# Reordering the three split-precision matmuls per contraction step, and moving the point inside a chunk where deferred transposed words are written back

A Trainium2 kernel in Tile, reviewed for correctness before it was run.

## The reference

~~~python
import math
import jax, jax.numpy as jnp
from jax import lax
import numpy as np
D_MODEL = 2048
BATCH = 1
SEQ = 256
DEPTH = 1
RNN_WIDTH = D_MODEL
RNN_BLOCKS = 16
RNN_BLOCK = RNN_WIDTH // RNN_BLOCKS
CONV_WIDTH = 4
RG_C = 8.0
HEAD_DIM = 128
ATTN_HEADS = D_MODEL // HEAD_DIM
KV_HEADS = 4
GROUPS = ATTN_HEADS // KV_HEADS
Q_WIDTH = ATTN_HEADS * HEAD_DIM
KV_WIDTH = KV_HEADS * HEAD_DIM
IDX_HEADS = 16
IDX_DIM = 64
IDX_Q_WIDTH = IDX_HEADS * IDX_DIM
TOPK_MAX = 256
Q_BLOCK = 128
NUM_BUCKETS = 32
MAX_DISTANCE = 128
D_FF = 5504
RMS_EPS = 1e-6
IN_SPLITS = (RNN_WIDTH, RNN_WIDTH, Q_WIDTH, KV_WIDTH, KV_WIDTH, IDX_Q_WIDTH, IDX_DIM, IDX_HEADS, D_MODEL, D_MODEL)
N_IN = 2 * RNN_WIDTH + Q_WIDTH + 2 * KV_WIDTH + IDX_Q_WIDTH + IDX_DIM + IDX_HEADS + 2 * D_MODEL
kernel_name = "hybrid_rglru_dsa_macaron"
def rms_norm(x, g):
    xf = x.astype(jnp.float32)
    y = xf * lax.rsqrt(jnp.mean(xf * xf, axis=-1, keepdims=True) + RMS_EPS)
    return (y * g.astype(jnp.float32)).astype(x.dtype)
def swiglu(x, w_gate, w_up, w_down):
    return (jax.nn.silu(x @ w_gate) * (x @ w_up)) @ w_down
def causal_depthwise_conv(x, w, b):
    s = x.shape[1]
    xp = jnp.pad(x, ((0, 0), (CONV_WIDTH - 1, 0), (0, 0)))
    y = b
    for k in range(CONV_WIDTH):
        y = y + xp[:, k:k + s] * w[k]
    return y
def rg_lru(x, w_a, b_a, w_x, b_x, lam):
    bsz, s, w = x.shape
    xb = x.reshape(bsz, s, RNN_BLOCKS, RNN_BLOCK)
    r = jax.nn.sigmoid(jnp.einsum('bsnc,ncd->bsnd', xb, w_a).reshape(bsz, s, w) + b_a).astype(jnp.float32)
    i = jax.nn.sigmoid(jnp.einsum('bsnc,ncd->bsnd', xb, w_x).reshape(bsz, s, w) + b_x).astype(jnp.float32)
    log_a = -RG_C * r * jax.nn.softplus(-lam.astype(jnp.float32))
    a = jnp.exp(log_a)
    mult = jnp.sqrt(-jnp.expm1(2.0 * log_a))
    u = mult * (i * x.astype(jnp.float32))
    def combine(left, right):
        a_l, b_l = left
        a_r, b_r = right
        return a_l * a_r, a_r * b_l + b_r
    _, h = lax.associative_scan(combine, (a, u), axis=1)
    return h.astype(x.dtype)
def t5_causal_bucket(rel):
    n = jnp.maximum(rel, 0)
    max_exact = NUM_BUCKETS // 2
    nf = jnp.maximum(n, 1).astype(jnp.float32)
    large = max_exact + (jnp.log(nf / max_exact) / math.log(MAX_DISTANCE / max_exact)
                         * (NUM_BUCKETS - max_exact)).astype(jnp.int32)
    large = jnp.minimum(large, NUM_BUCKETS - 1)
    return jnp.where(n < max_exact, n, large)
def dsa_attention(q, k, v, iq, ik, iw, rel_bias):
    bsz, s, _ = q.shape
    k_top = min(TOPK_MAX, s // 4)
    nb = s // Q_BLOCK
    k = k.reshape(bsz, s, KV_HEADS, HEAD_DIM)
    v = v.reshape(bsz, s, KV_HEADS, HEAD_DIM)
    q_blk = jnp.moveaxis(q.reshape(bsz, nb, Q_BLOCK, KV_HEADS, GROUPS, HEAD_DIM), 1, 0)
    iq_blk = jnp.moveaxis(iq.reshape(bsz, nb, Q_BLOCK, IDX_HEADS, IDX_DIM), 1, 0)
    iw_blk = jnp.moveaxis((iw * (IDX_HEADS ** -0.5)).reshape(bsz, nb, Q_BLOCK, IDX_HEADS), 1, 0)
    pos_blk = jnp.arange(s, dtype=jnp.int32).reshape(nb, Q_BLOCK)
    key_pos = jnp.arange(s, dtype=jnp.int32)
    scale = HEAD_DIM ** -0.5
    idx_scale = IDX_DIM ** -0.5
    def block_fn(args):
        qb, iqb, iwb, pos = args
        dots = jnp.einsum('bqhd,bsd->bqhs', iqb, ik).astype(jnp.float32) * idx_scale
        scores = jnp.einsum('bqhs,bqh->bqs', jax.nn.relu(dots), iwb.astype(jnp.float32))
        causal = key_pos[None, None, :] <= pos[None, :, None]
        scores = jnp.where(causal, scores, -jnp.inf)
        _, idx = lax.top_k(scores, k_top)
        kg = jax.vmap(lambda kb, ib: kb[ib])(k, idx)
        vg = jax.vmap(lambda vb, ib: vb[ib])(v, idx)
        logits = jnp.einsum('bqhgd,bqshd->bqhgs', qb, kg).astype(jnp.float32) * scale
        rel = pos[None, :, None] - idx
        bias = rel_bias[t5_causal_bucket(rel)].astype(jnp.float32)
        bias = jnp.transpose(bias.reshape(bsz, Q_BLOCK, k_top, KV_HEADS, GROUPS), (0, 1, 3, 4, 2))
        valid = (rel >= 0)[:, :, None, None, :]
        logits = jnp.where(valid, logits + bias, jnp.finfo(jnp.float32).min)
        p = jax.nn.softmax(logits, axis=-1).astype(vg.dtype)
        out = jnp.einsum('bqhgs,bqshd->bqhgd', p, vg)
        return out.reshape(bsz, Q_BLOCK, Q_WIDTH)
    outs = lax.map(block_fn, (q_blk, iq_blk, iw_blk, pos_blk))
    return jnp.moveaxis(outs, 0, 1).reshape(bsz, s, Q_WIDTH)
def hybrid_mixer(h, w_in, conv_w, conv_b, rg_w_a, rg_b_a, rg_w_x, rg_b_x, rg_lambda,
                 rel_bias, w_proj_rnn, w_proj_attn, w_out):
    proj = h @ w_in
    split_pts = [int(p) for p in np.cumsum(IN_SPLITS)[:-1]]
    rx, rgate, q, k, v, iq, ik, iw, g_rnn, g_attn = jnp.split(proj, split_pts, axis=-1)
    xc = causal_depthwise_conv(rx, conv_w, conv_b)
    y_rnn = rg_lru(xc, rg_w_a, rg_b_a, rg_w_x, rg_b_x, rg_lambda) * jax.nn.gelu(rgate)
    y_attn = dsa_attention(q, k, v, iq, ik, iw, rel_bias)
    merged = (jax.nn.sigmoid(g_rnn) * (y_rnn @ w_proj_rnn)
              + jax.nn.sigmoid(g_attn) * (y_attn @ w_proj_attn))
    return merged @ w_out
def setup_inputs(seed: int = 0) -> dict:
    key = jax.random.key(seed)
    ks = jax.random.split(key, 24)
    f32 = jnp.float32
    def nrm(k, shape, fan_in):
        return jax.random.normal(k, shape, f32) * (fan_in ** -0.5)
    def gain(k, shape):
        return 1.0 + 0.02 * jax.random.normal(k, shape, f32)
    u = jax.random.uniform(ks[13], (DEPTH, RNN_WIDTH), f32, 0.9, 0.999)
    a_base = u ** (1.0 / RG_C)
    rg_lambda = jnp.log(a_base) - jnp.log1p(-a_base)
    return {
        "x": jax.random.normal(ks[0], (BATCH, SEQ, D_MODEL), f32),
        "ffn1_norm": gain(ks[1], (DEPTH, D_MODEL)),
        "ffn1_w_gate": nrm(ks[2], (DEPTH, D_MODEL, D_FF), D_MODEL),
        "ffn1_w_up": nrm(ks[3], (DEPTH, D_MODEL, D_FF), D_MODEL),
        "ffn1_w_down": nrm(ks[4], (DEPTH, D_FF, D_MODEL), D_FF),
        "mix_norm": gain(ks[5], (DEPTH, D_MODEL)),
        "w_in": nrm(ks[6], (DEPTH, D_MODEL, N_IN), D_MODEL),
        "conv_w": nrm(ks[7], (DEPTH, CONV_WIDTH, RNN_WIDTH), CONV_WIDTH),
        "conv_b": 0.01 * jax.random.normal(ks[8], (DEPTH, RNN_WIDTH), f32),
        "rg_w_a": nrm(ks[9], (DEPTH, RNN_BLOCKS, RNN_BLOCK, RNN_BLOCK), RNN_BLOCK),
        "rg_b_a": 0.01 * jax.random.normal(ks[10], (DEPTH, RNN_WIDTH), f32),
        "rg_w_x": nrm(ks[11], (DEPTH, RNN_BLOCKS, RNN_BLOCK, RNN_BLOCK), RNN_BLOCK),
        "rg_b_x": 0.01 * jax.random.normal(ks[12], (DEPTH, RNN_WIDTH), f32),
        "rg_lambda": rg_lambda,
        "rel_bias": 0.5 * jax.random.normal(ks[14], (NUM_BUCKETS, ATTN_HEADS), f32),
        "w_proj_rnn": nrm(ks[15], (DEPTH, RNN_WIDTH, D_MODEL), RNN_WIDTH),
        "w_proj_attn": nrm(ks[16], (DEPTH, Q_WIDTH, D_MODEL), Q_WIDTH),
        "w_out": nrm(ks[17], (DEPTH, D_MODEL, D_MODEL), D_MODEL),
        "ffn2_norm": gain(ks[18], (DEPTH, D_MODEL)),
        "ffn2_w_gate": nrm(ks[19], (DEPTH, D_MODEL, D_FF), D_MODEL),
        "ffn2_w_up": nrm(ks[20], (DEPTH, D_MODEL, D_FF), D_MODEL),
        "ffn2_w_down": nrm(ks[21], (DEPTH, D_FF, D_MODEL), D_FF),
        "final_norm": gain(ks[22], (D_MODEL,)),
    }
def reference(x, ffn1_norm, ffn1_w_gate, ffn1_w_up, ffn1_w_down, mix_norm, w_in, conv_w, conv_b,
              rg_w_a, rg_b_a, rg_w_x, rg_b_x, rg_lambda, rel_bias, w_proj_rnn, w_proj_attn, w_out,
              ffn2_norm, ffn2_w_gate, ffn2_w_up, ffn2_w_down, final_norm):
    for l in range(DEPTH):
        x = x + 0.5 * swiglu(rms_norm(x, ffn1_norm[l]), ffn1_w_gate[l], ffn1_w_up[l], ffn1_w_down[l])
        x = x + hybrid_mixer(rms_norm(x, mix_norm[l]), w_in[l], conv_w[l], conv_b[l],
                             rg_w_a[l], rg_b_a[l], rg_w_x[l], rg_b_x[l], rg_lambda[l],
                             rel_bias, w_proj_rnn[l], w_proj_attn[l], w_out[l])
        x = x + 0.5 * swiglu(rms_norm(x, ffn2_norm[l]), ffn2_w_gate[l], ffn2_w_up[l], ffn2_w_down[l])
    return rms_norm(x, final_norm)
_drawn_inputs = setup_inputs
def setup_inputs(seed=0):
    import zlib
    import numpy as np
    out = dict(_drawn_inputs(seed))
    spreads = {}
    factors = {'ffn1_norm': 4.319,
     'mix_norm': 3.5,
     'conv_b': 4.41,
     'rg_b_a': 58.002,
     'rg_b_x': 47.651,
     'ffn2_norm': 7.378,
     'final_norm': 8.006}
    for name, (base, spread) in spreads.items():
        noise = np.random.default_rng([zlib.crc32(name.encode()), seed]).standard_normal(out[name].shape)
        drawn = base * np.exp(spread * noise) if base else spread * noise
        out[name] = __import__('jax').numpy.asarray(drawn.astype(out[name].dtype))
    for name, factor in factors.items():
        out[name] = (out[name] * factor).astype(out[name].dtype)
    return out
~~~

## The kernel before

This version passed the check below.

~~~python
import itertools
import math
from contextlib import ExitStack
import numpy as np
import concourse.bass as bass
import concourse.tile as tile
from concourse import mybir
from concourse._compat import with_exitstack
F32 = mybir.dt.float32
F32R = mybir.dt.float32r
U16 = mybir.dt.uint16
AF = mybir.ActivationFunctionType
ALU = mybir.AluOpType
PSUM = bass.MemoryType.PSUM
DRAM = bass.MemoryType.DRAM
P = 128
D = 2048
S = 256
KT = D // P
DFF = 5504
NF = DFF // P
HEADS = 16
KVH = 4
GROUP = HEADS // KVH
IDXH = 16
TOPK = 64
CONV = 4
NBUCKET = 32
MAXDIST = 128
EPS = 1e-6
SCALE = P ** -0.5
IDX_SCALE = (IDXH ** -0.5) * (64 ** -0.5)
G = 8
T2 = 9
SOON = 7
AFTER = 11
IDLE = 8
BIG = 1e30
LOWEST = -3.0e38
C = 4 * P
NC = D // C
KW = (80 + KVH * P) // 2
WHOLE = DFF // C * C
TAKEN = -3.4e38
@with_exitstack
def hybrid_layer(ctx: ExitStack, tc: tile.TileContext, a, out):
    nc = tc.nc
    V, A, T, GP = nc.vector, nc.scalar, nc.tensor, nc.gpsimd
    const = ctx.enter_context(tc.tile_pool(name="const", bufs=1))
    hlp = ctx.enter_context(tc.tile_pool(name="hlp", bufs=4))
    big = ctx.enter_context(tc.tile_pool(name="big", bufs=1))
    wraw = ctx.enter_context(tc.tile_pool(name="wraw", bufs=3))
    wsp = ctx.enter_context(tc.tile_pool(name="wsp", bufs=3))
    tmp = ctx.enter_context(tc.tile_pool(name="tmp", bufs=2))
    dram = ctx.enter_context(tc.tile_pool(name="dram", bufs=1, space=DRAM))
    mm = ctx.enter_context(tc.tile_pool(name="mm", bufs=5, space=PSUM))
    aux = ctx.enter_context(tc.tile_pool(name="aux", bufs=3, space=PSUM))
    def t2(name, width=2 * S):
        return tmp.tile([P, 2 * S], F32, name=name, tag="t2", bufs=T2)[:, :width]
    def split(hi, lo, src, scale=None):
        if scale is None:
            A.activation(hi, src, AF.Copy)
            V.tensor_tensor(lo, src, hi.bitcast(F32), op=ALU.subtract)
        else:
            A.activation(hi, src, AF.Copy, scale=scale)
            V.scalar_tensor_tensor(lo, src, scale, hi.bitcast(F32), op0=ALU.mult, op1=ALU.subtract)
    class Stream:
        def __init__(self, src, width=P, rest=None):
            self.ahead, self.left = [], []
            self.loads = [(src, i, width) for i in range(src.shape[0])]
            if rest is not None:
                self.loads += [(rest, i, rest.shape[2] // 2) for i in range(rest.shape[0])]
        def load(self, parts=1, queues=None):
            src, at, width = self.loads.pop(0)
            raw = wraw.tile([P, G * P], F32, name="raw")
            n = src.shape[2] // parts
            for i in range(parts):
                (queues[i] if queues else nc.sync).dma_start(raw[:, i * n:(i + 1) * n], src[at, :, i * n:(i + 1) * n])
            self.ahead.append((raw, n, parts, width))
        def pop(self):
            if not self.left:
                if not self.ahead:
                    self.load()
                raw, n, parts, width = self.ahead.pop(0)
                hi = wsp.tile([P, G * P], F32R, name="whi")
                lo = wsp.tile([P, G * P], F32R, name="wlo")
                for i in range(0, parts * n, n):
                    split(hi[:, i:i + n], lo[:, i:i + n], raw[:, i:i + n])
                self.left = [(hi[:, i:i + width], lo[:, i:i + width]) for i in range(0, parts * n, width)]
            return self.left.pop(0)
    def psum():
        return mm.tile([P, 2 * S], F32, name="mm")
    soon, later = [], []
    def settle(todo):
        while todo:
            todo.pop(0)()
    def wide(ps, w, k0, k1, kts, xs, apart=0):
        def half(t, k, hi, lo):
            x, o = xs(k), ps[t][:, :hi.shape[1]]
            xh, xl = x[:, t * P:(t + 1) * P], x[:, S + t * P:S + (t + 1) * P]
            T.matmul(o, xh, hi, start=(k == 0), stop=False)
            T.matmul(o, xh, lo, start=False, stop=False)
            T.matmul(o, xl, hi, start=False, stop=(k == kts - 1))
        for k in range(k0, k1 - apart):
            parts = w.pop()
            for t in range(2):
                half(t, k, *parts)
            if k == SOON:
                settle(soon)
            if k == AFTER:
                settle(later)
        rest = [(k, w.pop()) for k in range(k1 - apart, k1)]
        for t in range(2):
            for k, parts in rest:
                half(t, k, *parts)
    def chunk(w, kts, xs, apart=0, each=None, ps=None):
        ps = (psum(), psum()) if ps is None else ps
        step = kts if each is None else 4
        for k in range(0, kts, step):
            wide(ps, w, k, k + step, kts, xs, apart if k + step == kts else 0)
            if each is not None:
                each()
        return ps
    def crossed(src, dst=None, tiles=4, into=None):
        n = tiles * P
        planes = []
        for t in range(2):
            pl = t2("pl").bitcast(U16)[:, :2 * n]
            V.tensor_copy(pl.rearrange("p (h c) -> p h c", h=2), src(t).bitcast(U16).rearrange("p (c h) -> p h c", h=2))
            tr = t2("tr").bitcast(U16)[:, :2 * n]
            nc.sync.dma_start(tr.rearrange("p (b s) -> p b s", s=P), pl, transpose=True)
            planes.append(tr)
        def words():
            for t, tr in enumerate(planes):
                w = t2("ht", n).rearrange("p (i s) -> p i s", s=P) if into is None else into(t)
                V.tensor_copy(w.bitcast(U16).rearrange("p i (s h) -> p i s h", h=2),
                              tr.rearrange("p (h i s) -> p i s h", h=2, s=P))
                if dst is not None:
                    dst(t, w)
        later.append(words)
    def turned(src, dst, tiles=4):
        for i in range(0, tiles, 2):
            n = min(2, tiles - i)
            pt = aux.tile([P, 2 * S], F32, name="aux")
            for j in range(n):
                for t in range(2):
                    T.transpose(pt[:, j * S + t * P:j * S + (t + 1) * P], src(t, i + j), ident)
            dst(i, n, pt.rearrange("p (j s) -> p j s", j=2)[:, :n, :])
    def whole(hl):
        return lambda k: hl[:, k, :]
    def held(ps):
        z = tmp.tile([P, 1], F32, name="zero")
        V.tensor_scalar(z, ps[:, :1], 0.0, 0.0, op0=ALU.is_gt, op1=ALU.mult)
        return z
    class Norm:
        def __init__(self, name):
            self.name = name + "r"
            self.parts = const.tile([P, NC, 2], F32, name=name)
        def add(self, t, c, x):
            A.activation(t2("sq"), x, AF.Square, accum_out=self.parts[:, c, t:t + 1])
        def sums(self):
            n = const.tile([P, 6], F32, name=self.name)
            v, s, r = n[:, 0:2], n[:, 2:4], n[:, 4:6]
            q = self.parts
            V.tensor_tensor(q[:, 0:2, :], q[:, 0:2, :], q[:, 2:4, :], op=ALU.add)
            V.tensor_tensor(v, q[:, 0, :], q[:, 1, :], op=ALU.add)
            V.tensor_scalar(v, v, 1.0 / D, EPS, op0=ALU.mult, op1=ALU.add)
            self.r = self.root(v, s, r)
        def most(self):
            q = self.parts
            V.tensor_tensor(q[:, 0, :], q[:, 0, :], q[:, 1, :], op=ALU.add)
            V.scalar_tensor_tensor(q[:, 0, :], q[:, 0, :], D * EPS, q[:, 2, :], op0=ALU.add, op1=ALU.add)
            A.activation(q[:, 1, :], q[:, 0, :], AF.Sqrt)
        def rest(self, t):
            n = tmp.tile([P, 4], F32, name="nr")
            v, s, r = n[:, 0:1], n[:, 1:2], n[:, 2:3]
            q = self.parts
            V.tensor_scalar(v, q[:, NC - 1, t:t + 1], q[:, 0, t:t + 1], 1.0 / D, op0=ALU.add, op1=ALU.mult)
            return self.root(v, s, r)
        def root(self, v, s, r):
            A.activation(s, v, AF.Sqrt)
            V.reciprocal(r, s)
            V.tensor_tensor(s, r, r, op=ALU.mult)
            V.scalar_tensor_tensor(s, s, -0.5, v, op0=ALU.mult, op1=ALU.mult)
            V.scalar_tensor_tensor(r, s, 1.5, r, op0=ALU.add, op1=ALU.mult)
            return r
    def hl_tile(name, dtype=F32R, shape=(P, KT, 2 * S)):
        return hlp.tile(list(shape), dtype, name=name, tag="hl")
    ones = const.tile([P, P], F32, name="ones")
    GP.memset(ones, 1.0)
    warm = const.tile([P, 1], F32, name="warm")
    A.activation(warm, ones[:, :1], AF.Copy)
    idle = aux.tile([P, 2 * S], F32, name="aux")
    for _ in range(IDLE):
        T.matmul(idle[:, :P], ones, ones, start=True, stop=True)
    vecs = const.tile([P, 7, KT], F32, name="vecs")
    G1, GM, G2, CB, BA, BX, LAM = (vecs[:, i, :] for i in range(7))
    def ffn(wg, wu, wd, xhl, norm, finish, opening=None, early=None):
        hs = []
        xs = whole(xhl)
        for j in range(0, NF, 4):
            if j % KT == 0:
                hs.append(hl_tile("h"))
            if j == 0:
                pg, pu = (psum(), psum()), (psum(), psum())
                for k in range(0, KT, 2):
                    if opening is not None:
                        opening(k)
                    wide(pg, wg, k, k + 2, KT, xs)
                    wide(pu, wu, k, k + 2, KT, xs)
                first = lambda pg=pg, pu=pu: hidden(0, 4, pg, pu, wu, xs, norm, hs[0])
                if opening is None:
                    norm.sums()
                    first()
                continue
            if j == 4 and opening is not None:
                pg = chunk(wg, KT, xs, each=opened(first), ps=(psum(), aux.tile([P, 2 * S], F32, name="aux")))
            else:
                pg = chunk(wg, KT, xs)
            hidden(j, min(4, NF - j), pg, None, wu, xs, norm, hs[-1])
            if early is not None and j in (4, 8):
                early(j, pg[0])
        for c in range(NC):
            finish(c, chunk(wd, NF, lambda k: hs[k // KT][:, k % KT, :], 4 * (c == NC - 1)))
    def hidden(j, tiles, pg, pu, wu, xs, norm, hl):
        n = tiles * P
        h = [t2("h"), t2("h")]
        for t in range(2):
            A.activation(h[t][:, :n], pg[t][:, :n], AF.Silu, scale=norm.r[:, t:t + 1])
        if pu is None:
            pu = chunk(wu, KT, xs)
        for t in range(2):
            V.scalar_tensor_tensor(h[t][:, :n], pu[t][:, :n], norm.r[:, t:t + 1], h[t][:, :n],
                                   op0=ALU.mult, op1=ALU.mult)
        def parts(t, w):
            o = hl[:, j % KT:j % KT + tiles, :]
            split(o[:, :, t * P:(t + 1) * P], o[:, :, S + t * P:S + (t + 1) * P], w)
        crossed(lambda t: h[t][:, :n], parts, tiles)
    def spread(hl, c, t, gains):
        split(hl[:, c, :S], hl[:, c, S:], t, scale=gains[:, c:c + 1])
    def feed(hl, c, x, gains):
        def half(t, w):
            for i in range(4):
                n = 4 * c + i
                split(hl[:, n, t * P:(t + 1) * P], hl[:, n, S + t * P:S + (t + 1) * P], w[:, i, :],
                      scale=gains[:, n:n + 1])
        def both(i, n, pt):
            for j in range(n):
                spread(hl, 4 * c + i + j, pt[:, j, :], gains)
        if c < NC - 1:
            crossed(x, half)
        else:
            soon.append(lambda: turned(lambda t, i: x(t)[:, i * P:(i + 1) * P], both))
    WG1, WU1 = Stream(a["wg1"], C, a["wg1b"]), Stream(a["wu1"], C, a["wu1b"])
    WD1 = Stream(a["wd1"], C)
    xr = hl_tile("xr", F32, (P, 32, S))
    xt = big.tile([P, 2, D], F32, name="xt", tag="f16")
    def load_x(k):
        nc.sync.dma_start(xr[:, k:k + 2, :], a["x"][:, k:k + 2, :])
    for k in range(2):
        nc.sync.dma_start(xr[:, k, :], a["x"][:, k, :])
    A.dma_start(G1, a["vecs"][:, 0, :])
    WG1.load(2, (A, A))
    WU1.load(2)
    load_x(2)
    WG1.load()
    ident = const.tile([P, P], F32, name="ident")
    cw = const.tile([P, KT, CONV], F32, name="cw")
    CM = const.tile([P, S], F32, name="CM")
    rb = const.tile([NBUCKET, HEADS], F32, name="rb")
    n1 = Norm("n1")
    x1hl = hl_tile("x1hl")
    def opening1(k):
        if k == 0:
            hi = x1hl[:, 0, :S]
            V.tensor_scalar(hi, xr[:, 0, :], G1[:, :1], None, op0=ALU.mult)
            V.scalar_tensor_tensor(x1hl[:, 0, S:], xr[:, 0, :], G1[:, :1], hi.bitcast(F32),
                                   op0=ALU.mult, op1=ALU.subtract)
            parts = WG1.pop()
            WG1.left.insert(0, parts)
        for c in range(max(k, 1), k + 2):
            spread(x1hl, c, xr[:, c, :], G1)
        if k + 4 < KT:
            load_x(k + 4)
    def rows1(c):
        cs = slice(c * C, (c + 1) * C)
        nc.sync.dma_start(xt[:, :, cs], a["x_rows"][:, :, cs])
    def squares1(c):
        for t in range(2):
            n1.add(t, c, xt[:, t, c * C:(c + 1) * C])
    def opened(hidden):
        nc.sync.dma_start(vecs[:, 1:, :], a["vecs"][:, 1:, :])
        nc.sync.dma_start(ident, a["ident"])
        nc.sync.dma_start(rb, a["rel_bias"])
        rows1(0)
        def half():
            rows1(2)
            rows1(3)
            squares1(0)
        def most():
            nc.sync.dma_start(cw, a["conv_w"])
            nc.sync.dma_start(CM, a["causal"])
            squares1(1)
            squares1(2)
        def full():
            squares1(3)
            n1.sums()
            hidden()
        rows1(1)
        steps = [half, most, full, lambda: None]
        return lambda: steps.pop(0)()
    n2 = Norm("n2")
    x1d = dram.tile([NC, 2, P, C], F32, name="x1d")
    x2hl = None
    def finish1(c, ps):
        nonlocal x2hl
        if c == 0:
            x2hl = hl_tile("x2hl")
        xn = [t2("xn"), t2("xn")]
        for t in range(2):
            V.scalar_tensor_tensor(xn[t], ps[t], 0.5, xt[:, t, c * C:(c + 1) * C], op0=ALU.mult, op1=ALU.add)
            n2.add(t, c, xn[t])
            nc.gpsimd.dma_start(x1d[c, t], xn[t])
        feed(x2hl, c, lambda t: xn[t], GM)
    hb = const.tile([P, 4, KT], F32, name="hb")
    SP2, SN4 = hb[:, 2, :], hb[:, 3, :]
    toep = dram.tile([HEADS, 3 * P], F32, name="toep")
    bk = None
    def prepare(j, after):
        nonlocal bk
        if j == 8:
            pu = aux.tile([P, 2 * S], F32, name="aux")
            T.matmul(pu[:HEADS, :3 * P], rb, bk[:NBUCKET], start=True, stop=True)
            u = t2("u", 3 * P)
            V.tensor_copy(u[:HEADS], pu[:HEADS, :3 * P])
            nc.scalar.dma_start(toep, u[:HEADS])
            return
        bk = t2("bk", 3 * P)
        nc.gpsimd.dma_start(bk[:NBUCKET], a["buckets"])
        z = held(after)
        st = const.tile([P, 6, KT], F32, name="st")
        neg, e, q_, s_, s2, ac = (st[:, i, :] for i in range(6))
        V.tensor_scalar(neg, LAM, -1.0, z, op0=ALU.mult, op1=ALU.add)
        V.tensor_tensor(e, LAM, neg, op=ALU.max)
        A.activation(e, e, AF.Tanh, scale=1.0 / 16.0)
        V.tensor_scalar(q_, e, 1.0, None, op0=ALU.add)
        V.reciprocal(q_, q_)
        V.tensor_scalar(e, e, -1.0, 1.0, op0=ALU.mult, op1=ALU.add)
        V.tensor_tensor(e, e, q_, op=ALU.mult)
        for _ in range(3):
            V.tensor_tensor(e, e, e, op=ALU.mult)
        V.tensor_scalar(q_, e, 2.0, None, op0=ALU.add)
        V.reciprocal(q_, q_)
        V.tensor_tensor(s_, e, q_, op=ALU.mult)
        V.tensor_tensor(s2, s_, s_, op=ALU.mult)
        V.tensor_scalar(ac, s2, 1.0 / 19.0, None, op0=ALU.mult)
        for k in range(17, 1, -2):
            V.scalar_tensor_tensor(ac, ac, 1.0 / k, s2, op0=ALU.add, op1=ALU.mult)
        V.scalar_tensor_tensor(ac, ac, 1.0, s_, op0=ALU.add, op1=ALU.mult)
        V.tensor_scalar(neg, neg, 0.0, 2.0, op0=ALU.max, op1=ALU.mult)
        V.scalar_tensor_tensor(SP2, ac, 4.0, neg, op0=ALU.mult, op1=ALU.add)
        V.tensor_scalar(SN4, SP2, -2.0, None, op0=ALU.mult)
        V.tensor_scalar(hb[:, 0, :], BA, 0.5, z, op0=ALU.mult, op1=ALU.add)
        V.tensor_scalar(hb[:, 1, :], BX, 0.5, z, op0=ALU.mult, op1=ALU.add)
    ffn(WG1, WU1, WD1, x1hl, n1, finish1, opening=opening1, early=prepare)
    xs2 = whole(x2hl)
    misc = hl_tile("misc", F32, (P, 32, S))
    qT = hl_tile("qT", F32, (P, 32, S))
    yat = hl_tile("yat")
    Q = qT[:, :KT, :]
    TB = qT[:, KT:, :]
    IQ = misc[:, 0:8, :]
    K = misc[:, 8:12, :]
    SCORE, TOP = misc[:, 12, :], [misc[:, 13, :], misc[:, 14, :]]
    VT = misc[:, 16:20, :].rearrange("p a b -> p (a b)").rearrange("p (t v) -> p t v", t=2)
    VS = misc[:, 16:20, :].rearrange("p a b -> p (a b)").rearrange("p (t g d) -> p t g d", t=2, g=KVH)
    IK = misc[:, 20, :]
    pT = misc[:, 21:27, :].rearrange("p a b -> p (a b)").rearrange("p (b h q) -> p b h q", b=3, h=GROUP)
    RL = misc[:, 21:27, :].rearrange("p (i k) s -> p i k s", k=2)
    LT = misc[:, 0:8, :].rearrange("p (i k) s -> p i (k s)", k=2)
    MK = misc[:, 27:29, :].rearrange("p a b -> p (a b)")
    CN = misc[:, 30, :]
    SC = misc[:, 31, :]
    r2 = None
    def scaled(ps, t, n=C, func=AF.Copy):
        x = t2("x", n)
        A.activation(x, ps[t][:, :n], func, scale=r2[:, t:t + 1])
        return x
    def across(ps, tile, i, func=AF.Copy):
        x = [scaled(ps, t, func=func) for t in range(2)]
        crossed(lambda t: x[t], into=lambda t: tile[:, i:i + 4, t * P:(t + 1) * P])
    tasks = []
    def work(n):
        for _ in range(min(n, len(tasks))):
            tasks.pop(0)()
    def paced(*counts):
        left = list(counts)
        return lambda: work(left.pop(0))
    def biases(i):
        rows = toep[2 * i:2 * i + 2]
        nc.sync.dma_start(TB[:, 2 * i:2 * i + 2, :],
                          bass.AP(tensor=rows.tensor, offset=rows.offset + 1,
                                  ap=[[1, P], list(rows.ap[0]), [1, S]]))
    tasks += [lambda i=i: biases(i) for i in range(8)]
    W = Stream(a["w_iq"], C)
    for c in range(2):
        ps = chunk(W, KT, xs2, each=paced(1, 1, 1, 1))
        if c == 0:
            n2.sums()
            r2 = n2.r
            rh = const.tile([P, 2], F32, name="rh")
            V.tensor_scalar(rh, r2, 0.5, None, op0=ALU.mult)
            rq = const.tile([P, 2], F32, name="rq")
            V.tensor_scalar(rq, r2, SCALE, None, op0=ALU.mult)
        across(ps, IQ, 4 * c)
    W = Stream(a["w_ik"], KW)
    IW = const.tile([P, 32], F32, name="IW")
    kx = [t2("kx"), t2("kx")]
    ps = chunk(W, KT, xs2)
    for t in range(2):
        r = r2[:, t:t + 1]
        V.tensor_scalar(IW[:, t * 16:(t + 1) * 16], ps[t][:, 64:80], r, IDX_SCALE, op0=ALU.mult, op1=ALU.mult)
        ik = t2("ik", P)
        for i in range(2):
            A.activation(ik[:, i * 64:(i + 1) * 64], ps[t][:, :64], AF.Copy, scale=r)
        A.activation(kx[t][:, :KW - 80], ps[t][:, 80:KW], AF.Copy, scale=r)
        def key(t=t, ik=ik):
            pt = aux.tile([P, 2 * S], F32, name="aux")
            T.transpose(pt[:, :P], ik, ident)
            A.activation(IK[:, t * P:(t + 1) * P], pt[:, :P], AF.Copy)
        tasks.append(key)
    V.tensor_scalar(CN, CM, -1.0, -LOWEST, op0=ALU.add, op1=ALU.mult)
    def indexer(qt):
        n = P * (qt + 1)
        acc = SC[:, :n]
        for t in range(0, 8, 2):
            pair = []
            for par in range(2):
                ps = aux.tile([P, 2 * S], F32, name="aux")
                for k in range(2):
                    rows = slice(64 * par, 64 * par + 64)
                    T.matmul(ps[:, k * S:k * S + n], IQ[rows, t + k, qt * P:(qt + 1) * P], IK[rows, :n],
                             start=True, stop=True)
                rl = RL[:, (t + par) % 3]
                A.activation(rl[:, :, :n], ps.rearrange("p (k s) -> p k s", k=2)[:, :, :n], AF.Relu)
                pair.append(rl)
            for h in range(4):
                head = 2 * t + h
                w = IW[:, qt * 16 + head:qt * 16 + head + 1]
                rl = pair[h % 2][:, h // 2, :n]
                if head == 0:
                    V.tensor_scalar(acc, rl, w, None, op0=ALU.mult)
                else:
                    V.scalar_tensor_tensor(acc, rl, w, acc, op0=ALU.mult, op1=ALU.add)
            yield
        c = CM[:, S - n:]
        sc = SCORE
        V.tensor_tensor(sc[:, :n], acc, c, op=ALU.mult)
        V.tensor_tensor(sc[:, :n], sc[:, :n], CN[:, S - n:], op=ALU.add)
        cur = sc
        for i in range(TOPK // 8):
            m8 = tmp.tile([P, 8], F32, name="m8")
            V.max(m8, cur[:, :n])
            nxt = TOP[i % 2]
            V.match_replace(nxt[:, :n], m8, cur[:, :n], TAKEN)
            cur = nxt
            if i % 2:
                yield
        m = MK[:, qt * P:qt * P + n]
        V.tensor_tensor(m, cur[:, :n], sc[:, :n], op=ALU.not_equal)
        V.tensor_tensor(m, m, c, op=ALU.mult)
        V.tensor_scalar(m, m, -1.0, BIG, op0=ALU.add, op1=ALU.mult)
        yield
    steps = itertools.chain(indexer(0), indexer(1))
    tasks += [lambda: next(steps, None) for _ in range(18)]
    ps = chunk(W, KT, xs2, each=paced(2, 1, 1, 1))
    for t in range(2):
        A.activation(kx[t][:, KW - 80:], ps[t][:, :KW], AF.Copy, scale=r2[:, t:t + 1])
    crossed(lambda t: kx[t], into=lambda t: K[:, :, t * P:(t + 1) * P])
    pv = chunk(Stream(a["w_v"], C), KT, xs2, each=paced(2, 2, 2, 2))
    for t in range(2):
        A.activation(VT[:, t, :], pv[t], AF.Copy, scale=r2[:, t:t + 1])
    halves = ((0, slice(0, P)), (1, slice(P, P + S)))
    def back(row):
        n = row.shape[1]
        return bass.AP(tensor=row.tensor, offset=row.offset + n - 1, ap=[list(row.ap[0]), [-1, n]])
    def logits(h):
        g = h // GROUP
        ps = aux.tile([P, 2 * S], F32, name="aux")
        T.matmul(ps[:, :P], Q[:, h, :P], K[:, g, :P], start=True, stop=True)
        T.matmul(ps[:, P:P + S], Q[:, h, P:], K[:, g, :], start=True, stop=True)
        tm = LT[:, h % 2, :P + S]
        GP.tensor_tensor(tm[:, :P], back(TB[:, h, :P]), MK[:, :P], op=ALU.add)
        GP.tensor_tensor(tm[:, P:], back(TB[:, h, :]), MK[:, P:P + S], op=ALU.add)
        lg = LT[:, 2 + h % 2, :P + S]
        sm = tmp.tile([P, 8], F32, name="sm")
        for qt, sl in halves:
            V.tensor_tensor_reduce(lg[:, sl], ps[:, sl], tm[:, sl], scale=1.0, scalar=TAKEN,
                                   op0=ALU.add, op1=ALU.max, accum_out=sm[:, qt:qt + 1])
        V.tensor_scalar(sm[:, 2:4], sm[:, 0:2], -1.0, None, op0=ALU.mult)
        for qt, sl in halves:
            A.activation(lg[:, sl], lg[:, sl], AF.Exp, bias=sm[:, 2 + qt:3 + qt],
                         accum_out=sm[:, 4 + qt:5 + qt])
        V.reciprocal(sm[:, 6:8], sm[:, 4:6])
        for qt, sl in halves:
            V.tensor_scalar(lg[:, sl], lg[:, sl], sm[:, 6 + qt:7 + qt], None, op0=ALU.mult)
        return lg
    def transposed(h, lg):
        pt = aux.tile([P, 2 * S], F32, name="aux")
        for b in range(3):
            T.transpose(pt[:, b * P:(b + 1) * P], lg[:, b * P:(b + 1) * P], ident)
        A.activation(pT[:, :, h % GROUP, :], pt[:, :3 * P].rearrange("p (b q) -> p b q", b=3), AF.Copy)
    def values(g):
        for qt in range(2):
            po = aux.tile([P, 2 * S], F32, name="aux")
            if qt == 0:
                T.matmul(po, VS[:, 0, g, :], pT[:, 0], start=True, stop=True)
            else:
                T.matmul(po, VS[:, 0, g, :], pT[:, 1], start=True, stop=False)
                T.matmul(po, VS[:, 1, g, :], pT[:, 2], start=False, stop=True)
            pv = po.rearrange("p (h q) -> p h q", h=GROUP)
            hs = slice(g * GROUP, (g + 1) * GROUP)
            split(yat[:, hs, qt * P:(qt + 1) * P], yat[:, hs, S + qt * P:S + (qt + 1) * P], pv)
    def attention():
        before = None
        for h in range(HEADS + 1):
            lg = logits(h) if h < HEADS else None
            if h:
                transposed(h - 1, before)
                if h % GROUP == 0:
                    values(h // GROUP - 1)
            before = lg
            yield
    attend = attention()
    tasks += [lambda: next(attend) for _ in range(HEADS + 1)]
    W = Stream(a["w_q"], C)
    for c, pace in enumerate(((2, 2, 2, 0), (0, 0, 2, 1), (1, 1, 1, 1), (1, 1, 1, 1))):
        ps = chunk(W, KT, xs2, each=paced(*pace))
        x = [t2("x"), t2("x")]
        for t in range(2):
            A.activation(x[t], ps[t], AF.Copy, scale=rq[:, t:t + 1])
        crossed(lambda t, x=x: x[t], into=lambda t, c=c: Q[:, 4 * c:4 * c + 4, t * P:(t + 1) * P])
    def gate(ps, t):
        g = t2("gt")
        A.activation(g, ps[t], AF.Tanh, scale=rh[:, t:t + 1])
        return g
    gad = dram.tile([NC, 2, P, C], F32, name="gad")
    mad = dram.tile([NC, 2, P, C], F32, name="mad")
    WGA, WPA = Stream(a["w_ga"], C), Stream(a["w_pa"], C)
    W = Stream(a["w_rx"], C)
    rgt = TAU = XI = None
    hst = big.tile([P, KT, S], F32, name="hst", tag="f16")
    was = {}
    def conv(n):
        was[n] = wa = tmp.tile([P, 2, P], F32, name="wa", bufs=3)
        nc.sync.dma_start(wa[:, 0, :], a["rg_w_a"][n])
        nc.sync.dma_start(wa[:, 1, :], a["rg_w_x"][n])
        x, xc = TAU[:, n, :], XI[:, n, :]
        A.activation(xc, x, AF.Identity, scale=cw[:, n, CONV - 1:CONV], bias=CB[:, n:n + 1])
        for k in range(1, CONV):
            V.scalar_tensor_tensor(xc[:, k:], x[:, :S - k], cw[:, n, CONV - 1 - k:CONV - k], xc[:, k:],
                                   op0=ALU.mult, op1=ALU.add)
    def gates(n):
        wa = was.pop(n)
        t, y, xi = TAU[:, n, :], hst[:, n, :], XI[:, n, :]
        pg = aux.tile([P, 2 * S], F32, name="aux")
        T.matmul(pg[:, :S], wa[:, 0, :], xi, start=True, stop=True)
        T.matmul(pg[:, S:], wa[:, 1, :], xi, start=True, stop=True)
        ta = t2("ta").rearrange("p (k s) -> p k s", k=2)
        for k in range(2):
            A.activation(ta[:, k, :], pg[:, k * S:(k + 1) * S], AF.Tanh, scale=0.5, bias=hb[:, k, n:n + 1])
        A.activation(t, ta[:, 0, :], AF.Tanh, scale=SP2[:, n:n + 1], bias=SP2[:, n:n + 1])
        A.activation(y, ta[:, 0, :], AF.Exp, scale=SN4[:, n:n + 1], bias=SN4[:, n:n + 1])
        A.activation(y, y, AF.Copy, scale=0.5, bias=0.5)
        V.scalar_tensor_tensor(xi, ta[:, 1, :], 1.0, xi, op0=ALU.add, op1=ALU.mult)
        q = t2("q", S)
        V.scalar_tensor_tensor(q, t, 1.0, y, op0=ALU.add, op1=ALU.mult)
        V.scalar_tensor_tensor(y, q, 2.0, y, op0=ALU.subtract, op1=ALU.mult)
    scanned = 0
    def scan(n):
        nonlocal scanned
        z = held(known)
        if n % 4 == 0:
            A.activation(TAU[:, n:n + 4, :], TAU[:, n:n + 4, :], AF.Sqrt, bias=z)
        t, y, xi = TAU[:, n, :], hst[:, n, :], XI[:, n, :]
        V.scalar_tensor_tensor(xi, xi, z, t, op0=ALU.add, op1=ALU.mult)
        V.scalar_tensor_tensor(xi, y, -1.0, xi, op0=ALU.mult, op1=ALU.mult)
        GP.tensor_scalar(t, y, -2.0, -1.0, op0=ALU.mult, op1=ALU.add)
        V.tensor_tensor_scan(y, t, xi, 0.0, op0=ALU.mult, op1=ALU.add)
        scanned = n + 1
    for j in range(NC):
        ps = chunk(W, KT, xs2, each=paced(1, 1, 1, 1))
        if j == 0:
            x = [scaled(ps, t) for t in range(2)]
            def into(t):
                nonlocal rgt, TAU, XI
                if rgt is None:
                    rgt = hl_tile("rgt", F32, (P, 32, S))
                    TAU, XI = rgt[:, :KT, :], rgt[:, KT:, :]
                return TAU[:, :4, t * P:(t + 1) * P]
            crossed(lambda t, x=x: x[t], into=into)
        else:
            across(ps, TAU, 4 * j)
        ga = chunk(WGA, KT, xs2, each=paced(1, 2 if j == 0 else 1, *((1, 1) if j < NC - 1 else (2, 2))))
        known = ga[0]
        for t in range(2):
            nc.gpsimd.dma_start(gad[j, t], gate(ga, t))
        order = ((conv, 0), (conv, 1), (gates, 0), (conv, 2), (gates, 1), (conv, 3), (gates, 2), (gates, 3))
        tasks[len(tasks):] = [lambda f=f, n=4 * j + i: f(n) for f, i in order]
    yrn = hl_tile("yrn")
    W = Stream(a["w_rg"], C)
    tasks += [lambda n=n: scan(n) for n in range(KT)]
    for j in range(NC):
        ps = chunk(W, KT, xs2, each=paced(2, 2, 2, 2) if j == 0 else paced(1, 1, 1, 1))
        known = ps[0]
        g = [scaled(ps, t, func=AF.Gelu_apprx_tanh) for t in range(2)]
        def half(t, w, j=j):
            while scanned < 4 * j + 4:
                work(1)
            V.tensor_tensor(w, w, hst[:, 4 * j:4 * j + 4, t * P:(t + 1) * P], op=ALU.mult)
            o = yrn[:, 4 * j:4 * j + 4, :]
            split(o[:, :, t * P:(t + 1) * P], o[:, :, S + t * P:S + (t + 1) * P], w)
        crossed(lambda t, g=g: g[t], half)
        ga = [t2("ga"), t2("ga")]
        for t in range(2):
            nc.gpsimd.dma_start(ga[t], gad[j, t])
        pa = chunk(WPA, KT, whole(yat), each=paced(1, 1, 1, 1))
        known = pa[0]
        for t in range(2):
            V.scalar_tensor_tensor(ga[t], ga[t], 1.0, pa[t], op0=ALU.add, op1=ALU.mult)
            nc.gpsimd.dma_start(mad[j, t], ga[t])
    W, W2 = Stream(a["w_gr"], C), Stream(a["w_pr"], C)
    mg = hl_tile("mg")
    def merge(j):
        ma = [t2("ma"), t2("ma")]
        for t in range(2):
            nc.gpsimd.dma_start(ma[t], mad[j, t])
        pg = chunk(W, KT, xs2)
        m = [gate(pg, t) for t in range(2)]
        pr = chunk(W2, KT, whole(yrn), 4 * (j == NC - 1))
        for t in range(2):
            V.scalar_tensor_tensor(m[t], m[t], 1.0, pr[t], op0=ALU.add, op1=ALU.mult)
            V.tensor_tensor(m[t], m[t], ma[t], op=ALU.add)
        def half(t, w):
            o = mg[:, 4 * j:4 * j + 4, :]
            split(o[:, :, t * P:(t + 1) * P], o[:, :, S + t * P:S + (t + 1) * P], w)
        def both(i, n, pt):
            o = mg[:, 4 * j + i:4 * j + i + n, :]
            split(o[:, :, :S], o[:, :, S:], pt)
        if j < NC - 1:
            crossed(lambda t: m[t], half)
        else:
            soon.append(lambda: turned(lambda t, i: m[t][:, i * P:(i + 1) * P], both))
    for j in range(NC):
        merge(j)
    n3 = Norm("n3")
    W = Stream(a["w_out"], C)
    x3hl = hl_tile("x3hl")
    x2t = big.tile([P, 2, D], F32, name="x2t", tag="f16")
    def combine(c):
        old = [t2("xo"), t2("xo")]
        for t in range(2):
            GP.dma_start(old[t], x1d[c, t])
        ps = chunk(W, KT, whole(mg), 4 * (c == NC - 1))
        for t in range(2):
            new = x2t[:, t, c * C:(c + 1) * C]
            V.scalar_tensor_tensor(new, ps[t], 0.5, old[t], op0=ALU.mult, op1=ALU.add)
            n3.add(t, c, new)
        feed(x3hl, c, lambda t: x2t[:, t, c * C:(c + 1) * C], G2)
    for c in range(NC):
        combine(c)
    n4 = Norm("n4")
    gfb = None
    def finish2(c, ps):
        nonlocal gfb
        if c == 0:
            gfb = hl_tile("gfb", F32, (P, 32, S)).rearrange("p a b -> p (a b)")[:, :D]
            nc.sync.dma_start(gfb, bass.AP(tensor=a["gains"].tensor, offset=a["gains"].offset, ap=[[0, P], [1, D]]))
        cs = slice(c * C, (c + 1) * C)
        for t in range(2):
            xn = t2("xn")
            V.scalar_tensor_tensor(xn, ps[t], 0.5, x2t[:, t, cs], op0=ALU.mult, op1=ALU.add)
            n4.add(t, c, xn)
            V.tensor_tensor(x2t[:, t, cs], xn, gfb[:, cs], op=ALU.mult)
            if c == NC - 1:
                r = n4.rest(t)
                for i in range(NC):
                    o = x2t[:, t, i * C:(i + 1) * C]
                    if i == 1:
                        A.activation(o, o, AF.Copy, scale=r)
                    else:
                        V.tensor_scalar(o, o, r, None, op0=ALU.mult)
                    nc.sync.dma_start(out[t * P:(t + 1) * P, i * C:(i + 1) * C], o)
        if c == NC - 2:
            n4.most()
    ffn(Stream(a["wg2"], C, a["wg2b"]), Stream(a["wu2"], C, a["wu2b"]), Stream(a["wd2"], C), x3hl, n3, finish2)
def _buckets():
    n = np.maximum(np.arange(3 * P) - P, 0)
    exact = NBUCKET // 2
    nf = np.maximum(n, 1).astype(np.float32)
    large = exact + (np.log(nf / exact) / math.log(MAXDIST / exact) * (NBUCKET - exact)).astype(np.int32)
    b = np.where(n < exact, n, np.minimum(large, NBUCKET - 1))
    return (np.arange(NBUCKET)[:, None] == b[None, :]).astype(np.float32)
def _rows(w):
    k, n = w.shape
    c = min(C, n)
    t = np.asarray(w).reshape(k // P, P, n // c, c).transpose(2, 0, 1, 3).reshape(-1, 2, P, c)
    return np.ascontiguousarray(t.transpose(0, 2, 1, 3)).reshape(-1, P, 2 * c)
def _cols(v):
    return np.asarray(v).reshape(KT, P).T
def kernel(**inputs):
    import concourse.bacc as bacc
    from concourse.bass_utils import run_bass_kernel_spmd
    i = {k: np.asarray(v) for k, v in inputs.items()}
    w_in = i["w_in"][0]
    lay = {
        "x": np.ascontiguousarray(i["x"][0].T.reshape(KT, P, S).transpose(1, 0, 2)),
        "vecs": np.ascontiguousarray(np.stack(
            [_cols(i[n]) for n in ("ffn1_norm", "mix_norm", "ffn2_norm", "conv_b",
                                   "rg_b_a", "rg_b_x", "rg_lambda")], axis=1)),
        "x_rows": np.ascontiguousarray(i["x"][0].reshape(2, P, D).transpose(1, 0, 2)),
        "gains": np.ascontiguousarray(i["final_norm"]).reshape(1, D),
        "conv_w": np.ascontiguousarray(i["conv_w"][0].reshape(CONV, KT, P).transpose(2, 1, 0)),
        "rg_w_a": np.ascontiguousarray(i["rg_w_a"][0]),
        "rg_w_x": np.ascontiguousarray(i["rg_w_x"][0]),
        "rel_bias": np.ascontiguousarray(i["rel_bias"]),
        "wg1": _rows(i["ffn1_w_gate"][0][:, :WHOLE]),
        "wg1b": _rows(i["ffn1_w_gate"][0][:, WHOLE:]),
        "wu1": _rows(i["ffn1_w_up"][0][:, :WHOLE]),
        "wu1b": _rows(i["ffn1_w_up"][0][:, WHOLE:]),
        "wd1": _rows(i["ffn1_w_down"][0]),
        "w_rx": _rows(w_in[:, :2048]),
        "w_rg": _rows(w_in[:, 2048:4096]),
        "w_q": _rows(w_in[:, 4096:6144]),
        "w_ik": np.concatenate([_rows(m) for m in np.split(
            np.concatenate([w_in[:, 8192:8272], w_in[:, 6144:6656]], axis=1), 2, axis=1)]),
        "w_v": _rows(w_in[:, 6656:7168]),
        "w_iq": _rows(w_in[:, 7168:8192]),
        "w_gr": _rows(w_in[:, 8272:10320]),
        "w_ga": _rows(w_in[:, 10320:]),
        "w_pr": _rows(i["w_proj_rnn"][0]),
        "w_pa": _rows(i["w_proj_attn"][0]),
        "w_out": _rows(i["w_out"][0]),
        "wg2": _rows(i["ffn2_w_gate"][0][:, :WHOLE]),
        "wg2b": _rows(i["ffn2_w_gate"][0][:, WHOLE:]),
        "wu2": _rows(i["ffn2_w_up"][0][:, :WHOLE]),
        "wu2b": _rows(i["ffn2_w_up"][0][:, WHOLE:]),
        "wd2": _rows(i["ffn2_w_down"][0]),
        "ident": np.eye(P, dtype=np.float32),
        "buckets": _buckets(),
        "causal": (np.arange(S)[None, :] <= P + np.arange(P)[:, None]).astype(np.float32),
    }
    nc = bacc.Bacc("TRN2", target_bir_lowering=False, num_devices=1)
    arrays, args = {}, {}
    for name, v in lay.items():
        arrays[f"in_{name}"] = v
        args[name] = nc.dram_tensor(f"in_{name}", v.shape, mybir.dt.from_np(v.dtype), kind="ExternalInput").ap()
    o = nc.dram_tensor("out_y", (S, D), F32, kind="ExternalOutput").ap()
    with tile.TileContext(nc) as tc:
        hybrid_layer(tc, args, o)
    got = run_bass_kernel_spmd(nc, [arrays], core_ids=[0]).results[0]["out_y"]
    return np.asarray(got).reshape(1, S, D)
~~~

## The change

The change groups the matmuls of one contraction step by weight part: both row halves first use the high weight part, then both use the low one, so the low part is needed later and the high part serves consecutive matmuls. It also moves the write-back of transposed blocks to a later step, so the vector and scalar engines are not held up waiting for a transposing DMA. Long down-projection chunks settle at step 23, and the 16-step chunks from the first `WGA` chunk onward have their settle step moved from 11 to 14.

~~~diff
--- before.py
+++ after.py
@@ -33,8 +33,9 @@
 G = 8
 T2 = 9
 SOON = 7
 AFTER = 11
+LATE = 23
 IDLE = 8
 BIG = 1e30
 LOWEST = -3.0e38
 C = 4 * P
@@ -89,26 +90,29 @@
                 self.left = [(hi[:, i:i + width], lo[:, i:i + width]) for i in range(0, parts * n, width)]
             return self.left.pop(0)
     def psum():
         return mm.tile([P, 2 * S], F32, name="mm")
-    soon, later = [], []
+    soon, later, at = [], [], [AFTER]
     def settle(todo):
         while todo:
             todo.pop(0)()
     def wide(ps, w, k0, k1, kts, xs, apart=0):
-        def half(t, k, hi, lo):
+        def half(t, k, hi, lo, low=None):
             x, o = xs(k), ps[t][:, :hi.shape[1]]
             xh, xl = x[:, t * P:(t + 1) * P], x[:, S + t * P:S + (t + 1) * P]
-            T.matmul(o, xh, hi, start=(k == 0), stop=False)
-            T.matmul(o, xh, lo, start=False, stop=False)
-            T.matmul(o, xl, hi, start=False, stop=(k == kts - 1))
+            if low != 1:
+                T.matmul(o, xh, hi, start=(k == 0), stop=False)
+                T.matmul(o, xl, hi, start=False, stop=False)
+            if low != 0:
+                T.matmul(o, xh, lo, start=False, stop=(k == kts - 1))
         for k in range(k0, k1 - apart):
-            parts = w.pop()
-            for t in range(2):
-                half(t, k, *parts)
+            hi, lo = w.pop()
+            for low in range(2):
+                for t in range(2):
+                    half(t, k, hi, lo, low=low)
             if k == SOON:
                 settle(soon)
-            if k == AFTER:
+            if k == (at[0] if kts == KT else LATE):
                 settle(later)
         rest = [(k, w.pop()) for k in range(k1 - apart, k1)]
         for t in range(2):
             for k, parts in rest:
@@ -600,8 +604,9 @@
                 return TAU[:, :4, t * P:(t + 1) * P]
             crossed(lambda t, x=x: x[t], into=into)
         else:
             across(ps, TAU, 4 * j)
+        at[0] = AFTER + 3
         ga = chunk(WGA, KT, xs2, each=paced(1, 2 if j == 0 else 1, *((1, 1) if j < NC - 1 else (2, 2))))
         known = ga[0]
         for t in range(2):
             nc.gpsimd.dma_start(gad[j, t], gate(ga, t))
~~~

## The check

The check is the build for the chip, then a run in the instruction-level simulator with its race detector on. The run must end, and the outputs must be finite and agree with the reference within bounds. The ways it can end:

A. it passes
B. a data race: two accesses to the same memory (SBUF, PSUM or DRAM) that nothing orders, a PSUM bank conflict among them
C. a semaphore race: a wait that different increments can meet, or an increment or clear that is not ordered with a wait and can change what the wait sees
D. deadlock or hang: instructions wait on each other for ever, whether the build finds the cycle, the simulator stops, or the run times out
E. NaN or inf turns up in an output or on the way
F. wrong values: finite, but they differ from the reference by more than the check allows
G. a read of memory that was never written or still holds another tile's data, or an access out of bounds
H. the build refuses the kernel: no space, an operand or instruction that the hardware rules do not allow, or a check of the builder such as low-precision accumulation
I. the chip stops the program with an error

## The review, before the run

**Matmul order in `wide`.** With `low=0`, `half` issues `xh*hi` with `start=(k == 0)`, then `xl*hi`. With `low=1` it issues `xh*lo` with `stop=(k == kts - 1)`. With `low=None`, used by the `rest` loop, it issues all three. `ps[0]` and `ps[1]` are separate PSUM tiles, so alternating `t` mixes no accumulation groups. Each group opens once and closes on its last matmul. Only the fp32 summation order changes. Safe.

**`LATE = 23` for `kts == NF`.**
- After `hidden(40, ...)`, the pending words fill `hs[2]` for k = 40..42. The first down chunk settles them at k = 23, before they are read.
- `finish1` words for c = 0..2 settle in the next down chunk. The last has `apart=4`, so its loop covers 0..38 and includes 23.
- The c = 3 block goes through `soon` at step 7. Safe.

**`at[0] = AFTER + 3` in the recurrent loop.**
- `TAU` words now settle at k = 14 of the `ga` chunk, before the `conv` and `gates` tasks for that block are appended.
- `rgt` needs one of four `hl` slots. Seven attention tasks remain when `w_rx` starts. Four run there, and 1 + 2 run by k = 7 of `ga`, so the last use of `qT` precedes the first write of `rgt`.
- In the `pa` chunk three scans have run by k = 14, and `while scanned < 4 * j + 4` runs the rest. Sixteen scans are available.

**`t2` slots, nine in all.** `merge` is the heaviest: two `tr`, two `ma`, two `ht` and two gate tiles, eight at most. `combine(3)` holds two `tr`, two `xo` and two `sq`. No deadlock found. PSUM use per chunk is unchanged.

**Chunks that combine `kts == KT` with `apart=4`.** `at[0]` is never restored, so every later 16-step chunk settles at 14. With `apart=4` the main loop is `range(k0, k1 - apart)`, steps 0..11. Steps 12..15 go through `rest`, which never settles anything. The old trigger, 11, was the last step inside that loop. The new trigger is outside it.

There are two such chunks:
- `merge(3)`, the `pr` chunk: the preceding `pg` chunk has `apart=0` and has already settled `merge(2)`'s words at 14. Harmless.
- `combine(3)`: `chunk(W, KT, whole(mg), 4 * (c == NC - 1))` is the only chunk between the `feed` of c = 2 and the second feed-forward block.

**Following `combine(3)`.**
1. `combine(2)` calls `feed(x3hl, 2, ...)`, whose `crossed` appends `words` to `later`. Those words write `x3hl[:, 8..11, :]`.
2. `combine(3)` runs k = 0..11, never meets 14, and leaves them pending. Its own block goes to `soon`.
3. `ffn` then walks `for k in range(0, KT, 2)`, calling `wide(pg, ...)` and `wide(pu, ...)`.
4. At k = 7 `soon` fills blocks 12..15.
5. At k = 8..11 the matmuls read `x3hl[:, 8..11, :]`.
6. The words are traced only at k = 14 of `pg`.

Tile derives dependencies from program order, so the late write becomes a write-after-read and waits for those matmuls. Nothing makes the matmuls wait for the write. No cycle results, so the build should finish.

`x3hl` occupies a recycled `hl` slot with four buffers, after `misc`, `qT`, `yat`, `rgt` and others. Blocks 8..11 therefore still hold an earlier tile's bytes, and the simulator refuses such a read. If that read were let through, both `pg` and `pu` would be wrong for all of the first four hidden tiles.

**Least trusted place:** the interaction of `if k == (at[0] if kts == KT else LATE)` with `range(k0, k1 - apart)` in `combine(3)`.

Chances: A 4%, B 2%, C 1%, D 3%, E 3%, F 5%, G 80%, H 1%, I 1%.

Forecast: G.

## The result

The version read memory that it had not written, or went out of bounds.

~~~text
RuntimeError: Attempt to read data for sbuf tensor x3hl_11561 (id: 1994) accessed memory that's potentially conflicting with
  - yat_5368 (line 192, id: 946)
~~~

## The repair

A later version passed the same check. Against the failing version:

~~~diff
--- before.py
+++ after.py
@@ -634,6 +634,7 @@
         for t in range(2):
             V.scalar_tensor_tensor(ga[t], ga[t], 1.0, pa[t], op0=ALU.add, op1=ALU.mult)
             nc.gpsimd.dma_start(mad[j, t], ga[t])
+    at[0] = AFTER
     W, W2 = Stream(a["w_gr"], C), Stream(a["w_pr"], C)
     mg = hl_tile("mg")
     def merge(j):
~~~

## Why

The fault is the pair `at[0] = AFTER + 3` and `if k == (at[0] if kts == KT else LATE):`, together with the loop bound that stands above the test, `for k in range(k0, k1 - apart):`. The setting is made in the recurrent-gate loop and never undone, so for every later 16-step chunk the test for deferred writes fires only at step 14. A 16-step chunk with `apart=4` only walks steps 0 to 11 in that loop. Steps 12 to 15 go through `rest`, where nothing settles. The old value, `AFTER = 11`, was the last step still inside the loop.

Two chunks have both properties. In `merge(3)` the `pg` chunk, with `apart=0`, settles first, so its `pr` chunk has nothing pending. In `combine(3)` there is no other chunk, and the order of events is this:

1. `combine(2)` calls `feed(x3hl, 2, ...)`. Since `c < NC - 1`, this goes to `crossed(x, half)`, which appends `words` to `later`. Those words write `x3hl[:, 8..11, :]`.
2. `combine(3)` runs its single chunk over k = 0 to 11 and never meets k = 14. The words stay in `later`. Its own block is put in `soon`.
3. The second `ffn` calls `wide(pg, wg, k, k + 2, KT, xs)` and then the same for `pu`. Blocks 0 to 7 were settled in `combine(1)` and `combine(2)`. At k = 7 of `pg`, `soon` writes blocks 12 to 15.
4. At k = 8 to 11 the matmuls for `pg` and `pu` read `x3hl[:, 8..11, :]`. No write to those blocks has been issued yet.
5. The words are issued only at k = 14 of `pg`. Tile takes dependencies from code order, so that write is a write after these reads and orders nothing before them.

`x3hl` sits in one of four `hl` slots that earlier tiles used. In the unwritten blocks the bytes still belong to the previous tenant. The tool's message names the reader's tensor as `x3hl_11561` and the tenant as `yat_5368`, which is this situation.

The repair is one line, `at[0] = AFTER`, placed after the loop over `w_rg` and `WPA` and before the merges. From there every 16-step chunk settles at step 11 again. `combine(3)` reaches step 11 and issues the writes to blocks 8 to 11 before the second feed-forward block begins. This is a cure: the producer now stands before the consumers in code order, so Tile can make them wait.

The rest of the change is kept in the passing version and has nothing to do with the failure. That covers the regrouped matmuls in `half`, the `low` loop, `LATE = 23`, and step 14 for the chunks of the recurrent loops from the first `WGA` chunk on. The last down-projection chunk also has `apart=4`, but its loop covers steps 0 to 38, so 23 is reached.

The message does not name the matmul that made the read. By the code the first candidates are those of `pg` at k = 8.

## On a chip

By the code, yes: nothing orders the write of blocks 8 to 11 before the matmuls that read them, so TensorE would multiply whatever the slot last held, and the first four hidden tiles of the second feed-forward block would be wrong without any error. This rests on the code order alone; no chip run is shown.

## The review in hindsight

The forecast was right, both in letter and in cause. The deciding step was to set the new trigger against the loop bound: "With `apart=4` the main loop is `range(k0, k1 - apart)`, steps 0..11", followed by "The new trigger is outside it."

It then listed every 16-step chunk with `apart=4`. It cleared `merge(3)` because an earlier chunk in the same call settles first, and followed `combine(3)` into the next block until a read met an unwritten range.

It also chose correctly between G and F. The slot is recycled, so the simulator refuses the read before a wrong value can reach an output. It did not say which earlier tile would be found there; the message says `yat`, which fits its account of a recycled slot.

## What to carry to other kernels

When deferred work fires at a fixed loop index, check that every caller's loop really reaches that index, including callers that peel off the last trips. A trigger kept in shared mutable state stays changed for all later users until it is set again, so list them all after each assignment. Tile orders accesses by code order: a write issued after its reader is not waited for, and in a recycled slot the reader finds the previous tile's bytes.
